# A change to a kernel

A Trainium2 kernel in Tile. Each change is traced through the code before it is run; then its result is given, and at the end why.

## The inputs

From the reference program:

~~~python
D_MODEL = 1024
BATCH = 1
SEQ = 2048
DEPTH = 1
N_META = 16
SSM_WIDTH = D_MODEL // 2
SSM_GROUP = 16
SSM_GROUPS = SSM_WIDTH // SSM_GROUP
SSM_STATE = 64
MLSTM_WIDTH = D_MODEL // 2
MLSTM_HEADS = 4
MLSTM_HEAD_DIM = MLSTM_WIDTH // MLSTM_HEADS
MLSTM_CHUNK = 64
QK_CONV = 4
FFN_DIM = 2816
FFN_CONV = 3
NORM_EPS = 1e-6
PAD_LOG_INPUT_GATE = -1e4
IN_WIDTHS = (SSM_WIDTH, MLSTM_WIDTH, MLSTM_WIDTH, MLSTM_WIDTH, MLSTM_WIDTH, MLSTM_HEADS, MLSTM_HEADS, D_MODEL, D_MODEL)
IN_SPLITS = tuple(int(s) for s in np.cumsum(IN_WIDTHS)[:-1])
N_IN = int(sum(IN_WIDTHS))
kernel_name = 'hybrid_s5_mlstm_gated_trunk'
~~~

The reference program's inputs, by name, type and shape:

~~~text
x: float32 [1, 2048, 1024]
meta_tokens: float32 [16, 1024]
g_mix_pre: float32 [1, 1024]
g_mix_post: float32 [1, 1024]
w_in: float32 [1, 1024, 4616]
b_gates: float32 [1, 8]
ssm_lambda_re: float32 [1, 32, 64]
ssm_lambda_im: float32 [1, 32, 64]
ssm_b_re: float32 [1, 32, 64, 16]
ssm_b_im: float32 [1, 32, 64, 16]
ssm_c_re: float32 [1, 32, 16, 64]
ssm_c_im: float32 [1, 32, 16, 64]
ssm_d: float32 [1, 32, 16]
ssm_log_dt: float32 [1, 32]
w_ssm_glu: float32 [1, 512, 512]
w_qk_conv: float32 [1, 4, 1024]
b_qk_conv: float32 [1, 1024]
g_head_norm: float32 [1, 512]
w_branch_ssm: float32 [1, 512, 1024]
w_branch_mlstm: float32 [1, 512, 1024]
w_out: float32 [1, 1024, 1024]
g_ffn_pre: float32 [1, 1024]
g_ffn_post: float32 [1, 1024]
w_ffn_gate: float32 [1, 1024, 2816]
w_ffn_up: float32 [1, 1024, 2816]
w_ffn_conv: float32 [1, 3, 2816]
b_ffn_conv: float32 [1, 2816]
w_ffn_down: float32 [1, 2816, 1024]
~~~

## The kernel

This version passes the check below. Parts that the changes do not touch are left out, as marked.

~~~python
import math
from contextlib import ExitStack
import concourse.bass as bass
import concourse.tile as tile
from concourse import mybir
from concourse._compat import with_exitstack
from concourse.masks import make_identity
F32 = mybir.dt.float32
F32R = mybir.dt.float32r
I32 = mybir.dt.int32
AF = mybir.ActivationFunctionType
ALU = mybir.AluOpType
# ... lines 13 to 15 left out
NM = 16
D = 1024
KD = 8
FF = 2816
NF = 22
# ... lines 21 to 24 left out
PS_BUFS = {"mm": 2, "ac": 4, "tp": 2}
# ... lines 26 to 29 left out
        self.pl, self.prefix, self.bufs = pl, prefix, bufs
    def tile(self, shape, dt, tag, name):
        return self.pl.tile(shape, dt, tag=self.prefix + tag, name=name, bufs=self.bufs)
def tok_tiles():
    yield 0, 0, NM
    for i in range(16):
        yield i + 1, NM + 128 * i, 128
# ... lines 37 to 46 left out
):
    nc = tc.nc
    S, V, G, P, T = nc.scalar, nc.vector, nc.gpsimd, nc.sync, nc.tensor
    def pool(stack, name, bufs=1, side=None, space=None):
# ... lines 51 to 53 left out
        if space is not None:
# ... lines 55 to 71 left out
    y_d = dp.tile([NF, 128, 2048], F32, name="y_d")
    s_d = dp.tile([8, 4, 128, 11, 128], F32, name="s_d")
    wt_d = dp.tile([2, 4, 128, 11, 256], F32, name="wt_d")
    yo_d = dp.tile([16, 128, 512], F32, name="yo_d")
# ... lines 76 to 84 left out
    S.activation(neghalf[:, 1:2], neghalf[:, 0:1], AF.Copy)
    def bcast_row(dst, src_row):
        P.dma_start(out=dst, in_=src_row.partition_broadcast(dst.shape[0]))
    def rstd_of(pl, ssq, rows, n, scale):
        ms = pl.tile([128, n], F32, tag="ms", name="ms")
        V.tensor_scalar(ms[:rows], ssq[:rows], scale, EPS, ALU.mult, ALU.add)
        rs = pl.tile([128, n], F32, tag="rs", name="rs")
        G.tensor_tensor(rs[:rows], ms[:rows], neghalf[:rows, :n], ALU.pow)
        return rs
# ... lines 94 to 98 left out
        P.dma_start(out=g3, in_=g_ffn_pre)
        P.dma_start(out=cwf, in_=conv_f)
        P.dma_start(out=cbf, in_=b_f)
    def norm_rows(t, pl, t0, rows, post=None):
        xt, hs = t[:, 0:D], t[:, D:2 * D]
        if post is None:
# ... lines 105 to 116 left out
        rs = rstd_of(pl, ssq, rows, 1, 1.0 / D)
        V.tensor_scalar(hs[:rows], xt[:rows], rs[:rows], None, ALU.mult)
    def norm_cols(t, t0, rows):
# ... lines 120 to 122 left out
        for q in range(8 // per):
            tp = pst("tp", [128, per, rows])
            for j in range(per):
                k = q * per + j
                T.transpose(tp[:, j, :], hs[:rows, k * 128:(k + 1) * 128], ident[:rows, :rows])
            ks = slice(q * per, q * per + per)
            V.tensor_tensor(hr[:, ks, :rows], tp, g3[:, ks].unsqueeze(2).to_broadcast([128, per, rows]), ALU.mult)
        P.dma_start(out=h2_d[:, :, t0:t0 + rows], in_=hr[:, :, :rows])
    def split_w(pl, ws, n, scale=1.0):
        wh = pl.tile([128, n], F32R, tag="wh", name="wh")
        wl = pl.tile([128, n], F32R, tag="wl", name="wl")
        S.activation(wh, ws, AF.Copy, scale=scale)
# ... lines 135 to 139 left out
    def load_w(pl, src, n, scale=1.0):
        ws = pl.tile([128, n], F32, tag="ws", name="ws")
        P.dma_start(out=ws, in_=src)
# ... lines 143 to 146 left out
    def mm3(ps, lh, ll, rh, rl, first, last):
        T.matmul(out=ps, lhsT=lh, rhs=rh, start=first, stop=False)
        T.matmul(out=ps, lhsT=lh, rhs=rl, start=False, stop=False)
        T.matmul(out=ps, lhsT=ll, rhs=rh, start=False, stop=last)
    def mm3x(ps, lh, ll, rh, rl, first, last):
        T.matmul(out=ps, lhsT=lh, rhs=rh, start=first, stop=False, skip_group_check=True)
# ... lines 153 to 158 left out
    def pst(tag, shape):
        return psp.tile(shape, F32, tag=tag, name=tag, bufs=PS_BUFS[tag])
# ... lines 161 to 171 left out
    tiles = list(tok_tiles())
    with ExitStack() as phV:
# ... lines 174 to 177 left out
        P.dma_start(out=g1, in_=g_mix_pre)
        vh1 = [dw.tile([128, D], F32R, tag="wh", name="vh1") for _ in range(2)]
        vl1 = [dw.tile([128, D], F32R, tag="wl", name="vl1") for _ in range(2)]
# ... lines 181 to 183 left out
        def split(hi, lo, w):
            S.activation(hi, w, AF.Copy)
            V.tensor_tensor(lo, w, hi.bitcast(F32), ALU.subtract)
        def v_weights(k):
# ... lines 188 to 190 left out
            split(vh0[:, k:k + 2, 8:264], vl0[:, k:k + 2, 8:264], ws[:, :, 0:256])
            v1 = lambda t: t[k // 4].rearrange("p (k n) -> p k n", k=4)[:, k % 4:k % 4 + 2]
            split(v1(vh1), v1(vl1), ws[:, :, 256:512])
        def h_piece(c0, n, k0, nk):
            xs = ap_.tile([128, 576], F32, tag="xs", name="xs", bufs=3)[:, :nk * n].rearrange("p (k c) -> p k c", k=nk)
            P.dma_start(out=xs, in_=h0_t[k0 * 128:(k0 + nk) * 128, c0:c0 + n].rearrange("(k p) c -> p k c", k=nk))
            for i in range(nk):
                k = k0 + i
                dh, dl = hTh[:, k, c0:c0 + n], hTl[:, k, c0:c0 + n]
                S.activation(dh, xs[:, i], AF.Copy, scale=g1[:, k:k + 1])
# ... lines 201 to 209 left out
        def v_tile(i, t0, rows):
            R = slice(0, rows)
            p0 = pst("mm", [128, 264])
            p1 = pst("ac", [128, 256])
# ... lines 214 to 218 left out
            S.activation(ev[R, 0:264], p0[R], AF.Copy, scale=RS[R, i:i + 1])
# ... lines 220 to 225 left out
        P.dma_start(out=wg, in_=w_g.rearrange("(k p) n -> p k n", k=KD))
        split(vh0[:, :, 0:8], vl0[:, :, 0:8], wg)
# ... lines 228 to 233 left out
        for c in range(5):
# ... lines 235 to 238 left out
            while ti < 17 and tiles[ti][1] + tiles[ti][2] <= end:
# ... lines 240 to 243 left out
        tpr = pst("tp", [17, 128])
# ... lines 245 to 247 left out
        P.dma_start(out=rs_d, in_=rsr)
        bcast_row(rb[:, 0:NM], rs_d[0:1, 0:NM])
        P.dma_start(out=rb[:, NM:L], in_=rs_d[1:17, :].rearrange("a t -> (a t)").partition_broadcast(128))
    def v_round(pl, dst, src):
        V.tensor_scalar(dst, src, MAGIC, None, ALU.add)
        V.tensor_scalar(dst, dst, MAGIC, None, ALU.subtract)
    def v_exp(pl, xin, n, pre):
# ... lines 255 to 271 left out
        for src in (n1, nn):
            V.tensor_scalar(src, src, 127.0, 8388608.0, ALU.add, ALU.mult)
            ii = t("ii", I32)
            V.tensor_copy(ii, src)
# ... lines 276 to 304 left out
    def dense_tiles(m, pieces=TN, tags=("mm",)):
        wh, wl = load_w(dw, w_m[m], D)
        for i, (n0, n) in enumerate(pieces):
            ps = pst(tags[i % len(tags)], [128, n])
            for k in range(KD):
                mm3(ps, wh[:, k], wl[:, k], hTh[:, k, n0:n0 + n], hTl[:, k, n0:n0 + n], k == 0, k == KD - 1)
            yield n0, n, ps
    TG = [(NM - 2 + 410 * i, 410) for i in range(5)]
    def dense_gate(m, pl, dst):
        for n0, n, ps in dense_tiles(m, TG):
# ... lines 315 to 317 left out
            P.dma_start(out=dst[:, n0:n0 + n], in_=ev[:, :n])
    def dense_u(m, pl):
        for n0, n, ps in dense_tiles(28 + m, [(344 * i, 344) for i in range(6)], ("ac", "mm")):
            if n0 % 1032 == 0:
                ut = pl.tile([128, 8, 129], F32, tag="ut", name="ut")
            c0 = (n0 % 1032) // 8
            V.tensor_tensor(ut[:, :, c0:c0 + 43], ps.rearrange("p (c j) -> p j c", j=8),
# ... lines 325 to 330 left out
    def ssm(pl):
        def load_blk(blk):
# ... lines 333 to 336 left out
            for dst, src in ((wi, win_d), (tt, tt_d), (w1, wo1_d)):
                P.dma_start(out=dst.rearrange("p g c -> p (g c)"), in_=src[blk])
# ... lines 339 to 343 left out
        for blk in range(8):
            wi, tt, w1, et, ug = nxt
            for g in range(4):
# ... lines 347 to 360 left out
                vp = pst("ac", [128, C8])
                T.matmul(out=vp, lhsT=wi[:, g, :], rhs=ug[:, g, :])
                vs = pl.tile([128, C8], F32, tag="vs", name="vs")
                S.activation(vs[0:64], vp[64:128], AF.Copy)
                S.activation(vs[64:128], vp[0:64], AF.Copy)
# ... lines 366 to 376 left out
                S.activation(xs[0:64, 1:C8], xr[64:128, 0:C8 - 1], AF.Copy)
                S.activation(xs[64:128, 1:C8], xr[0:64, 0:C8 - 1], AF.Copy)
                V.tensor_tensor(xs[:, 1:C8], xs[:, 1:C8], ssf[:, 0:C8 - 1], ALU.mult)
                V.tensor_tensor(xc[:, 1:C8], xc[:, 1:C8], xs[:, 1:C8], ALU.subtract)
                yp = pst("ac", [128, C8])
# ... lines 382 to 384 left out
                S.activation(yo, yp, AF.Copy)
# ... lines 386 to 388 left out
    def dense_qk(m, pl, wt, bt):
        prev = None
        for n0, n, ps in dense_tiles(m):
            buf = pl.tile([128, 3 + 414], F32, tag="buf", name="buf", bufs=3)
            if prev is None:
# ... lines 394 to 406 left out
    def mlstm(pl):
# ... lines 408 to 411 left out
        for c, t0, rows in tok_tiles():
# ... lines 413 to 424 left out
            sp_ = pst("ac", [rows, 4, rows])
# ... lines 426 to 432 left out
            tp = pst("tp", [rows, 4, 128])
            for h in range(4):
                T.transpose(tp[:, h, :], kt[:, h, R], ident)
            kw = pl.tile([128, 4, 128], F32, tag="kw", name="kw")
            V.tensor_tensor(kw[R], tp, colv(W_t)[R].unsqueeze(2).to_broadcast([rows, 4, 128]), ALU.mult)
            if cst is not None:
# ... lines 439 to 443 left out
            dn = pl.tile([128, 4], F32, tag="dn", name="dn")
            junk = pl.tile([128, 128], F32, tag="junk", name="junk")
            tots = []
            for hp_ in range(2):
                tot = pst("ac", [rows, 2, 129])
                for i in range(2):
                    h = hp_ * 2 + i
                    T.matmul(out=tot[:, i, :], lhsT=arg[R, h, R], rhs=vt[R, h, :], start=True, stop=cst is None)
                    if cst is not None:
                        T.matmul(out=tot[:, i, :], lhsT=qs[:, h, R], rhs=cst[:, h, :], start=False, stop=True)
                S.activation(dn[R, hp_ * 2:hp_ * 2 + 2], tot[:, :, 128], AF.Abs)
# ... lines 455 to 457 left out
                tots.append(tot)
            V.tensor_tensor(dn[R], dn[R], colv(EM_t)[R], ALU.max)
            V.reciprocal(dn[R], dn[R])
            ms = pl.tile([128, 4], F32, tag="ms", name="ms")
            V.tensor_tensor(ms[R], dn[R], dn[R], ALU.mult)
            V.tensor_tensor(ms[R], ms[R], ssq[R], ALU.mult)
            V.tensor_scalar(ms[R], ms[R], 1.0 / 128, EPS, ALU.mult, ALU.add)
            rs = pl.tile([128, 4], F32, tag="rs", name="rs")
            G.tensor_tensor(rs[R], ms[R], neghalf[R, 0:4], ALU.pow)
            V.tensor_tensor(rs[R], rs[R], dn[R], ALU.mult)
            yb = pl.tile([128, 512], F32, tag="yb", name="yb")
            for h in range(4):
                V.scalar_tensor_tensor(yb[R, h * 128:(h + 1) * 128], tots[h // 2][:, h % 2, 0:128], rs[R, h:h + 1],
                                       ghb[R, h * 128:(h + 1) * 128], ALU.mult, ALU.mult)
            P.dma_start(out=yb_d[t0:t0 + rows, :], in_=yb[R])
            if c < 16:
                cn = pl.tile([128, 4, 129], F32, tag="cst", name="cst")
                for hp_ in range(2):
                    cp = pst("ac", [128, 2, 129])
# ... lines 477 to 479 left out
                    if cst is None:
# ... lines 481 to 499 left out
    with ExitStack() as phG:
# ... lines 501 to 527 left out
        for r0, c0, c1 in ((128, 1, 17), (NM, 0, 1)):
            V.scalar_tensor_tensor(lf[:r0, :, c0:c1], f3[:r0, :, c0:c1], 0.0, q3[:r0, :, c0:c1], ALU.min,
                                   ALU.subtract)
            V.tensor_copy(li[:r0, :, c0:c1], gb_[:r0, 0:4, c0:c1])
        tpr = pst("tp", [68, 2, 128])
# ... lines 533 to 544 left out
        tpc = pst("tp", [1, 2, 68])
# ... lines 546 to 562 left out
        dm = pst("ac", [128, 2, 68])
# ... lines 564 to 566 left out
        mc = pst("ac", [68, 2])
# ... lines 568 to 577 left out
        P.dma_start(out=nmx_d, in_=nmx)
        em = gw.tile([68, 128], F32, name="em")
        V.tensor_tensor(em, b, mx, ALU.add)
        S.activation(em, em, AF.Exp, scale=-1.0)
        V.tensor_scalar(em, em, QK_GAIN, None, ALU.mult)
        wr = gw.tile([68, 128], F32, name="wr")
        S.activation(wr, A, AF.Exp, bias=nmE)
        tb = pst("tp", [128, 3, 68])
# ... lines 586 to 592 left out
    with ExitStack() as phS:
# ... lines 594 to 597 left out
        P.dma_start(out=lre, in_=lam_re)
        P.dma_start(out=lim, in_=lam_im)
        P.dma_start(out=ldt, in_=log_dt)
# ... lines 601 to 624 left out
        def powers(pl, Xc, Xs, top):
            n = 1
            while n < top:
# ... lines 628 to 662 left out
        den, t1, t2 = t32("den"), t32("t1"), t32("t2")
        V.tensor_tensor(den, lre, lre, ALU.mult)
        V.tensor_tensor(t1, lim, lim, ALU.mult)
        V.tensor_tensor(den, den, t1, ALU.add)
        V.reciprocal(den, den)
        zre, zim = t32("zre"), t32("zim")
        V.tensor_tensor(t1, nr, lre, ALU.mult)
        V.tensor_tensor(t2, abi, lim, ALU.mult)
        V.tensor_tensor(t1, t1, t2, ALU.add)
        V.tensor_tensor(zre, t1, den, ALU.mult)
        V.tensor_tensor(t1, abi, lre, ALU.mult)
        V.tensor_tensor(t2, nr, lim, ALU.mult)
        V.tensor_tensor(t1, t1, t2, ALU.subtract)
        V.tensor_tensor(zim, t1, den, ALU.mult)
# ... lines 677 to 689 left out
        for dst, src in ((Bt, sb), (Bs, sb_sw), (Ct, sc), (Cs, sc_sw)):
            P.dma_start(out=dst, in_=src)
# ... lines 692 to 705 left out
        P.dma_start(out=dcol[112:128, :], in_=ssm_d)
        dd = big("dd", "x2")
        V.tensor_tensor(dd, bc(dcol), ident[:, 112:128].unsqueeze(1).to_broadcast([128, 32, 16]), ALU.mult)
        for blk in range(8):
# ... lines 710 to 715 left out
            def comb(dst, pa, ca, pb, cb, eng):
                tmp = sw.tile(shp, F32, tag="cmb", name="cmb")
                eng.tensor_tensor(dst, pa, ca, ALU.mult)
                eng.tensor_tensor(tmp, pb, cb, ALU.mult)
                eng.tensor_tensor(dst, dst, tmp, ALU.subtract)
# ... lines 721 to 725 left out
            tpw = pst("tp", [128, 4, 128])
            kp = pst("ac", [128, 4, 16])
# ... lines 728 to 732 left out
            S.activation(wi, tpw.rearrange("p g c -> p (g c)"), AF.Copy)
# ... lines 734 to 737 left out
            if blk % 2:
                tps = []
                for hf in range(2):
                    tps.append(pst("ac", [128, 4, 128]))
# ... lines 742 to 745 left out
                for b2 in range(2):
                    ttt = sw.tile([128, 4, 16, 8], F32, tag="ttt", name="ttt")
                    for hf in range(2):
                        S.activation(ttt[:, :, :, hf * 4:hf * 4 + 4],
                                     tps[hf].rearrange("p j (b g h) -> p b g h j", b=2, g=4)[:, b2], AF.Copy)
# ... lines 751 to 762 left out
        P.dma_start(out=wt, in_=conv_qk)
        P.dma_start(out=bt, in_=b_qk)
# ... lines 765 to 770 left out
    def mk_tile(dt=F32):
        return mk.tile([128, 4 * 520], dt, tag="mk", name="mk", bufs=3)
# ... lines 773 to 775 left out
    for b in range(4):
# ... lines 777 to 780 left out
        blkC.append((ts, n, pieces, rowt))
    ya = {}
    def tr4(src, t0, rows):
        yt = cz.tile([128, 520], F32, tag="ya", name="yt", bufs=2)[:, :512]
        P.dma_start(out=yt[:rows], in_=src[t0:t0 + rows, :])
        tp = pst("tp", [128, 4, rows])
        for j in range(4):
            T.transpose(tp[:, j, :], yt[:rows, j * 128:(j + 1) * 128], ident[:rows, :rows])
        return tp
    def front_a(b):
        cs, nc_ = (1, 65) if b == 0 else (2 + 64 * b, 64)
        if b % 2:
            yaT, yah, yal = t4(0).bitcast(F32), t4(1), t4(2)
        else:
            yaT, yah, yal = (mk_tile(d).rearrange("p (m w) -> p m w", m=4) for d in (F32, F32R, F32R))
        w = 8 * nc_
        for m in range(4):
# ... lines 798 to 802 left out
            S.activation(yah[:, m, :w], yaT[:, m, :w], AF.Copy)
# ... lines 804 to 819 left out
    def t4(i):
        return c1.tile([128, 4, 514], F32R, tag=f"t{i}", name=f"t{i}")
    yb2, y2 = {}, {}
    def glu(b):
        ts, n, pieces, rowt = blkC[b]
        yaT, yah, yal = ya[b]
        y2h, y2l = t4(4), t4(5)
        for m in range(4):
# ... lines 828 to 830 left out
            for p0, pn in pieces:
                ps = pst("mm", [128, pn])
# ... lines 833 to 837 left out
                S.activation(y2h[:, m, p0:p0 + pn], tg[:, :pn], AF.Copy)
                V.tensor_tensor(y2l[:, m, p0:p0 + pn], tg[:, :pn], y2h[:, m, p0:p0 + pn].bitcast(F32), ALU.subtract)
        y2[b] = (y2h, y2l)
    def front_b(b):
        ts, n, pieces, rowt = blkC[b]
        ybh, ybl = t4(6), t4(7)
        for c0, rows in rowt:
            cl = slice(c0, c0 + rows)
            ot = cz.tile([128, 4, 128], F32, tag="ot", name="ot", bufs=3)
            P.dma_start(out=ot[:, :, :rows], in_=o_d[:, :, ts + c0:ts + c0 + rows].rearrange("m p t -> p m t"))
            tp = tr4(yb_d, ts + c0, rows)
            V.scalar_tensor_tensor(ot[:, :, :rows], ot[:, :, :rows], 1.0, tp, ALU.add, ALU.mult)
            S.activation(ybh[:, :, cl], ot[:, :, :rows], AF.Copy)
            V.tensor_tensor(ybl[:, :, cl], ot[:, :, :rows], ybh[:, :, cl].bitcast(F32), ALU.subtract)
        yb2[b] = (ybh, ybl)
    mg = {}
    def branches(b):
# ... lines 855 to 857 left out
        mh, ml = [t4(8), t4(9)], [t4(10), t4(11)]
        for m in range(8):
# ... lines 860 to 864 left out
            for p0, pn in pieces:
                pc = slice(p0, p0 + pn)
                pb = pst("mm", [128, pn])
# ... lines 868 to 870 left out
                pa = pst("ac", [128, pn])
# ... lines 872 to 876 left out
                S.activation(mhm, gat[:, 0, pc], AF.Copy)
# ... lines 878 to 881 left out
    def out_proj(b):
# ... lines 883 to 885 left out
        for nh in range(2):
            pss = {}
            for i, (c0, rows) in enumerate(rowt):
                pss[i] = pst("mm" if rows == 2 else "ac", [rows, 512])
            for k in range(KD):
                if k % 2 == 0:
                    ws = dw.tile([128, D], F32, tag="ws", name="ws")
                    P.dma_start(out=ws.rearrange("p (k n) -> p k n", k=2),
                                in_=w_out[k * 128:(k + 2) * 128, nh * 512:(nh + 1) * 512].rearrange(
# ... lines 895 to 897 left out
                for i, (c0, rows) in enumerate(rowt):
                    mm3(pss[i], mh[k // 4][:, k % 4, c0:c0 + rows], ml[k // 4][:, k % 4, c0:c0 + rows], wh, wl,
                        k == 0, k == KD - 1)
            for i, (c0, rows) in enumerate(rowt):
                o = cp.tile([128, 512], F32, tag="o0", name="o0", bufs=OB)
                if b == 3 and nh and i % 2:
                    V.tensor_copy(o[:rows], pss[i])
                else:
                    S.activation(o[:rows], pss[i], AF.Copy)
                os_[i, nh] = o
                if b == 3:
                    P.dma_start(out=o3_d[i * 128:(i + 1) * 128, nh * 512:(nh + 1) * 512], in_=o)
        op[b] = os_
    def out_post(b, i):
        ts, n, pieces, rowt = blkC[b]
        c0, rows = rowt[i]
        o2 = [op[b][i, nh] for nh in range(2)]
        ssq = cp.tile([128, 2], F32, tag="ssq2", name="ssq2", bufs=4)
        for nh in range(2):
            jk = cp.tile([128, 512], F32, tag="jk", name="jk", bufs=2)
            S.activation(jk[:rows], o2[nh][:rows], AF.Square, accum_out=ssq[:rows, nh:nh + 1])
        sq = cp.tile([128, 1], F32, tag="sq", name="sq", bufs=4)
        V.tensor_tensor(sq[:rows], ssq[:rows, 0:1], ssq[:rows, 1:2], ALU.add)
        rs = rstd_of(cp, sq, rows, 1, 1.0 / D)
        src = meta[14:16, :] if rows == 2 else x[ts + c0 - NM:ts + c0 - NM + rows, :]
        for hh in range(2):
            cs_ = slice(hh * 512, hh * 512 + 512)
            xt = cp.tile([128, 512], F32, tag="xh", name="xh", bufs=3)
            P.dma_start(out=xt[:rows], in_=src[:, cs_])
            o = o2[hh]
            V.scalar_tensor_tensor(o[:rows], o[:rows], rs[:rows], g2b[:rows, cs_], ALU.mult, ALU.mult)
            V.tensor_tensor(o[:rows], o[:rows], xt[:rows], ALU.add)
            P.dma_start(out=h1_d[ts + c0:ts + c0 + rows, cs_], in_=o[:rows])
    def norm_block(b, pl):
        for c0, rows in blkC[b][3]:
            t = mk_tile()
            norm_rows(t, pl, blkC[b][0] + c0, rows)
            norm_cols(t, blkC[b][0] + c0, rows)
    WX = (514, 512)
    def op_load(p, hf, half):
        w = WX[p]
        t = mk_tile()[:, 0:4 * w].rearrange("p (k c) -> p k c", k=2)
        ks = slice(4 * half + 2 * hf, 4 * half + 2 * hf + 2)
        if p == 0:
            G.memset(t[:, :, 0:2], 0.0)
            P.dma_start(out=t[:, :, 2:2 * w], in_=h2_d[:, ks, 14:14 + 2 * w - 2])
        else:
            P.dma_start(out=t, in_=h2_d[:, ks, 1040:1040 + 2 * w])
        return t[:, :, 0:w], t[:, :, w:2 * w]
    def op_split(op, p, hf, src):
        hi, lo = (o[:, 2 * hf:2 * hf + 2, 0:WX[p]] for o in op)
        S.activation(hi, src, AF.Copy)
        V.tensor_tensor(lo, src, hi.bitcast(F32), ALU.subtract)
    def ops_first(p):
        op = {n: (t4(2 * i), t4(2 * i + 1)) for i, n in enumerate((1, 6, 2, 7))}
        for hf in range(2):
            b11, b12 = op_load(p, hf, 0)
            op_split(op[1], p, hf, b11)
            b21, b22 = op_load(p, hf, 1)
            V.tensor_tensor(b11, b12, b11, ALU.subtract)
            V.tensor_tensor(b12, b22, b12, ALU.subtract)
            V.tensor_tensor(b22, b22, b11, ALU.subtract)
            op_split(op[6], p, hf, b22)
            op_split(op[2], p, hf, b21)
            op_split(op[7], p, hf, b12)
        return op
    def ops_second(p, op, last):
        op.update({5: (t4(8), t4(9)), 4: (t4(10), t4(11)), 3: last()})
        for hf in range(2):
            b11, b12 = op_load(p, hf, 0)
            b21, b22 = op_load(p, hf, 1)
            V.tensor_tensor(b11, b12, b11, ALU.subtract)
            op_split(op[5], p, hf, b11)
            V.tensor_tensor(b12, b22, b11, ALU.subtract)
            V.tensor_tensor(b21, b21, b12, ALU.subtract)
            op_split(op[4], p, hf, b21)
            op_split(op[3], p, hf, b22)
    def sums_piece(hf):
        t1, t2 = (mk_tile()[:, 0:2048].rearrange("p (k c) -> p k c", k=2) for _ in range(2))
        for t, k0 in ((t1, 2 * hf), (t2, 4 + 2 * hf)):
            P.dma_start(out=t, in_=h2_d[:, k0:k0 + 2, 1040:2064])
        b11, b12, b21, b22 = t1[:, :, 0:512], t1[:, :, 512:1024], t2[:, :, 0:512], t2[:, :, 512:1024]
        V.tensor_tensor(b11, b12, b11, ALU.subtract)
        V.tensor_tensor(b12, b22, b12, ALU.subtract)
# ... lines 982 to 987 stand in the diff
        src = {1: h2_d[:, 0:4, 1040:1552], 2: h2_d[:, 4:8, 1040:1552], 3: h2_d[:, 4:8, 1552:2064],
               5: t13_d[:, :, 0:512], 7: t13_d[:, :, 512:1024], 4: t42_d[:, :, 0:512], 6: t42_d[:, :, 512:1024]}[n]
        t = mk_tile()[:, 0:2048].rearrange("p (k c) -> p k c", k=4)
        P.dma_start(out=t, in_=src)
        op[n] = tiles
        for hf in range(2):
            op_split(op[n], 1, hf, t[:, 2 * hf:2 * hf + 2])
    def down_weight_sums(nh, k):
        kn = min(2, 11 - k)
        t = mk_tile()[:, 0:kn * 1024].rearrange("p (k b n) -> p k b n", k=kn, b=4)
        for h in range(2):
# ... lines 999 to 1019 stand in the diff
    def weight_op(out_, n, pl, tag, src):
        t = pl.tile([128, 2, 512], F32R, tag=tag, name=f"w{n}")
        S.activation(t[:, 0], src, AF.Copy)
        V.tensor_tensor(t[:, 1], src, t[:, 0].bitcast(F32), ALU.subtract)
        out_[n] = t.rearrange("p a (k f) -> p a k f", k=4)
    def weights_first(m, s):
        wg = dw.tile([128, D], F32, tag="ws", name="wg")
        P.dma_start(out=wg, in_=w_gate[m])
        wu = dw.tile([128, D], F32, tag="ws", name="wu")
        P.dma_start(out=wu, in_=w_up[m])
        a11, a12, a21, a22 = wg[:, 0:512], wg[:, 512:D], wu[:, 0:512], wu[:, 512:D]
        out_ = {}
        s1, s2, s3 = s
        weight_op(out_, 1, dw, "wh", a11)
        V.tensor_tensor(s1, a21, a22, ALU.add)
        V.tensor_tensor(s2, s1, a11, ALU.subtract)
        weight_op(out_, 6, dw, "wh", s2)
        weight_op(out_, 2, dw, "wl", a12)
        V.tensor_tensor(s3, a11, a21, ALU.subtract)
        weight_op(out_, 7, dw, "wl", s3)
        return out_, s1, s2, a11, a12, a21, a22
    ffn_constants()
    glu(0)
    front_b(0)
    posts = lambda b: [lambda i=i: out_post(b, i) for i in range(len(blkC[b][3]))]
    for b in range(4):
        done = branches(b)
        if b < 3:
            front_a(b + 1)
            front_b(b + 1)
        else:
            for j in range(2):
                norm_block(j, Small(cr, "n", 2))
        if b:
            with tc.issue_after(done.ins):
                for f in posts(b - 1):
                    f()
        out_proj(b)
        if b < 3:
            glu(b + 1)
    op0 = ops_first(0)
    w0 = weights_first(0, [cz.tile([128, 520], F32, tag="ya", name="s", bufs=2)[:, 0:512] for _ in range(2)]
                       + [cz.tile([128, 512], F32, tag="ot", name="s", bufs=3)])
    phC.close()
    if stop == "C":
        return
    phD = ExitStack()
    hq = pool(phD, "hq", side="right")
    def q4(i):
        return hq.tile([128, 4, 514], F32R, tag=f"q{i}", name=f"q{i}")
    phX = ExitStack()
    du = pool(phX, "du")
    dx = pool(phX, "dx")
    dsm = Small(dx, "n", 2)
    def weights(m):
        return weights_first(m, [du.tile([128, 512], F32, tag=f"s{i}", name=f"s{i}") for i in (1, 2, 3)])
    def weights_second(out_, s1, s2, a11, a12, a21, a22):
        weight_op(out_, 5, dx, "w5", s1)
        weight_op(out_, 4, dx, "w4", a22)
        s4 = du.tile([128, 512], F32, tag="s3", name="s4")
        V.tensor_tensor(s4, a12, s2, ALU.subtract)
        weight_op(out_, 3, dx, "w3", s4)
        return out_
    def ffn_unit(p, m, op, wt, then=None):
        w = WX[p]
        gp_ = du.tile([128, 1028], F32, tag="gp", name="gp")
        if p:
            G.tensor_copy(gp_[:, 2:4], halo[:, m])
        x0 = 0 if p == 0 else 4
        ups = []
        def piece(p0, pn):
            def prod(ps, n, first):
                for k in range(4):
                    mm3x(ps, wt[n][:, 0, k], wt[n][:, 1, k], op[n][0][:, k, p0:p0 + pn], op[n][1][:, k, p0:p0 + pn],
                         first and k == 0, k == 3)
            A, B = pst("ac", [128, pn]), pst("mm", [128, pn])
            u1 = du.tile([128, 512], F32, tag="u1", name="u1", bufs=2)[:, 0:pn]
            u2 = dx.tile([128, 512], F32, tag="u2", name="u2", bufs=2)[:, 0:pn]
            u3 = dx.tile([128, 512], F32, tag="u3", name="u3", bufs=2)[:, 0:pn]
            prod(A, 1, True)
            S.activation(u1, A, AF.Copy)
            yield
            prod(B, 6, True)
            V.tensor_tensor(u2, B, u1, ALU.add)
            yield
            prod(A, 2, False)
            S.activation(gp_[:, x0 + p0:x0 + p0 + pn], A, AF.Copy)
            yield
            prod(B, 7, False)
            V.tensor_tensor(u3, B, u1, ALU.add)
            yield
            C = pst("ac", [128, pn])
            prod(C, 5, True)
            V.tensor_tensor(u3, C, u3, ALU.add)
            yield
            prod(B, 4, False)
            V.tensor_tensor(u1, B, u1, ALU.add)
            yield
            prod(C, 3, False)
            V.tensor_tensor(gp_[:, x0 + w + p0:x0 + w + p0 + pn], C, u2, ALU.add)
            ups.append((x0 + p0 - 4, u1, pn))
            ups.append((x0 + w + p0 - 4, u3, pn))
            yield
        if p == 0:
            for _ in zip(piece(0, 258), piece(258, 256)):
                pass
        else:
            for _ in piece(0, 512):
                pass
        if then:
            then()
        if p == 0:
            G.tensor_copy(halo[:, m], gp_[:, 1026:1028])
        xe = x0 + w - 4
        for o0, o1 in ((0, xe), (xe, 1024)):
            c = dx.tile([128, 514], F32, tag="cc", name="cc", bufs=3)[:, 0:o1 - o0]
            S.activation(c, gp_[:, o0 + 2:o1 + 2], AF.Identity, scale=cwf[:, m, 0:1], bias=cbf[:, m:m + 1])
            for j in (1, 2):
                V.scalar_tensor_tensor(c, gp_[:, o0 + 2 + j:o1 + 2 + j], cwf[:, m, j:j + 1], c, ALU.mult, ALU.add)
            S.activation(c, c, AF.Gelu_apprx_tanh)
            for at, u, pn in ups:
                a, e = max(at, 0), at + pn
                if o0 <= a and e <= o1:
                    V.tensor_tensor(c[:, a - o0:e - o0], c[:, a - o0:e - o0], u[:, a - at:pn], ALU.mult)
            P.dma_start(out=y_d[m, :, p * 1024 + o0:p * 1024 + o1], in_=c)
    s1, s2 = (du.tile([128, 512], F32, tag=f"s{i}", name=f"s{i}") for i in (1, 2))
    V.tensor_tensor(s1, w0[5], w0[6], ALU.add)
    V.tensor_tensor(s2, s1, w0[3], ALU.subtract)
    wt = weights_second(w0[0], s1, s2, *w0[3:])
# ... lines 1149 to 1154 stand in the diff
            op_again(n, op1, (t4(2 * i), t4(2 * i + 1)))
    for m in range(NF):
        if m:
            wt = weights_second(*weights(m))
        if 1 <= m < 9:
            b, c0, rows = late[m - 1]
            if m == 5:
                post = mk_tile()
# ... lines 1163 to 1175 stand in the diff
    op_again(5, op1, (t4(8), t4(9)))
    op_again(4, op1, (t4(10), t4(11)))
    op_again(3, op1, (q4(0), q4(1)))
    ORDER = (1, 6, 2, 7, 5, 4, 3)
    wmain, wrest = {}, {}
    def down_src(nh, n, k0, k1):
        if n in (1, 2, 3):
            r0 = 11 * (n > 1)
            c0 = nh * 512 + 256 * (n == 3)
            return w_down[(r0 + k0) * 128:(r0 + k1) * 128, c0:c0 + 256].rearrange("(k p) n -> p k n", k=k1 - k0)
# ... lines 1186 to 1277 stand in the diff
        V.tensor_tensor(u2, B, u1, ALU.add)
        prod(A, 2, False)
        done(0, 0, A)
        prod(B, 7, False)
        V.tensor_tensor(u3, B, u1, ALU.add)
        C = pst("ac", [128, 256])
        prod(C, 5, True)
        V.tensor_tensor(c[2], C, u3, ALU.add)
        done(1, 1, c[2])
        prod(B, 4, False)
        V.tensor_tensor(c[1], B, u1, ALU.add)
        done(1, 0, c[1])
        if nh:
            finish(tl[1], o[1])
        prod(C, 3, False)
        V.tensor_tensor(c[0], C, u2, ALU.add)
        done(0, 1, c[0])
        if nh:
# ... lines 1296 to 1342 stand in the diff
    import numpy as np
    a = {k: np.asarray(v) for k, v in i.items()}
    w = a["w_in"][0]
    kt = lambda m: np.ascontiguousarray(m.reshape(8, 128, -1).transpose(1, 0, 2))
    def stat(mat, k):
        n = mat.shape[1] // 128
        return mat.reshape(k, 128, n, 128).transpose(2, 1, 0, 3).reshape(n, 128, k * 128)
    u, q, kk, v, o = (w[:, j * 512:(j + 1) * 512] for j in range(5))
    gates, ga, gb = w[:, 2560:2568], w[:, 2568:3592], w[:, 3592:4616]
    rep = lambda p: np.concatenate([p, p], axis=0)
    st = lambda p, s: np.concatenate([p, s], axis=0)
    bre, bim = (a[n][0].transpose(1, 0, 2) for n in ("ssm_b_re", "ssm_b_im"))
    cre, cim = (a[n][0].transpose(2, 0, 1) for n in ("ssm_c_re", "ssm_c_im"))
    row = lambda n: a[n].reshape(1, -1)
    conv = lambda c, n: c.reshape(c.shape[0], n, 128).transpose(2, 1, 0)
    return {
        "x": a["x"][0],
        "meta": a["meta_tokens"],
        "h0_t": np.concatenate([a["meta_tokens"], a["x"][0]], axis=0).T,
        "g_mix_pre": a["g_mix_pre"].reshape(8, 128).T,
        "g_mix_post": row("g_mix_post"),
        "w_v": v,
        "w_g": gates,
        "w_m": stat(np.concatenate([q, kk, o, ga, gb, u], axis=1), 8),
        "b_gates": row("b_gates"),
        "lam_re": rep(a["ssm_lambda_re"][0].T),
        "lam_im": rep(a["ssm_lambda_im"][0].T),
        "log_dt": np.repeat(a["ssm_log_dt"], 128, axis=0),
        "sb": st(bre, bim),
        "sb_sw": st(bim, bre),
        "sc": st(cre, cim),
        "sc_sw": st(cim, cre),
        "ssm_d": a["ssm_d"][0].T,
        "w_glu": stat(a["w_ssm_glu"][0], 4).reshape(2, 2, 128, 512).transpose(0, 2, 1, 3).reshape(2, 128, 1024),
        "conv_qk": conv(a["w_qk_conv"][0], 8),
        "b_qk": a["b_qk_conv"].reshape(8, 128).T,
        "g_head": row("g_head_norm"),
        "w_ba": np.concatenate([stat(a["w_branch_mlstm"][0], 4), stat(a["w_branch_ssm"][0], 4)], axis=2),
        "w_out": a["w_out"][0],
        "g_ffn_pre": a["g_ffn_pre"].reshape(8, 128).T,
        "g_ffn_post": row("g_ffn_post"),
        "w_gate": stat(a["w_ffn_gate"][0], 8),
        "w_up": stat(a["w_ffn_up"][0], 8),
        "conv_f": conv(a["w_ffn_conv"][0], NF),
        "b_f": a["b_ffn_conv"].reshape(NF, 128).T,
        "w_down": a["w_ffn_down"][0],
    }
def kernel(**inputs):
    import numpy as _np
    import concourse.bacc as _bacc
    import concourse.tile as _tile
    from concourse import mybir as _mybir
    from concourse.bass_utils import run_bass_kernel_spmd as _run
    nc = _bacc.Bacc("TRN2", target_bir_lowering=False, num_devices=1)
    arrays, args = {}, []
    for name, a in layouts(inputs).items():
        a = _np.ascontiguousarray(a)
        arrays[f"in_{name}_dram"] = a
        args.append(nc.dram_tensor(f"in_{name}_dram", a.shape, _mybir.dt.from_np(a.dtype), kind="ExternalInput").ap())
    args.append(nc.dram_tensor("out_0_dram", (2048, 1024), _mybir.dt.float32, kind="ExternalOutput").ap())
    with _tile.TileContext(nc, schedule_with_timeline_sim=True) as tc:
        mixer_ffn_kernel(tc, *args)
    r = _run(nc, [arrays], core_ids=[0])
    return r.results[0]["out_0_dram"].reshape(1, 2048, 1024)
~~~

## The check

Each version is built for the chip and then run in the instruction-level simulator with its race detector on. The run must end, and the outputs must be finite and agree with the reference within bounds. A version can fail by a data race, a semaphore race, a deadlock, NaN or inf, wrong values, a read of memory that it has not written, or a refusal by the build. The simulator fills memory that was never written with NaN and refuses most reads of bytes that still belong to an earlier tile. Tile gives a tile its slot at its first write; tiles of one tag take their slots in the order in which the code first writes them, while other ready work may be reordered; a deadlock over slots is found when the kernel is built. The race detector takes semaphore waits and drains, with what follows from them, as order. Queue order serves between TensorE's matmuls and transposes, except in the row-tile case below; on another engine it does not order a compute instruction's write after an earlier compute instruction's read, whatever the distance. It also counts as data races, when nothing orders them, two engines on one PSUM bank and 32-partition quadrant, reads included; two matmuls from different row tiles of one tiling mode into one bank and quadrant; and two Pool instructions in which different Q7 cores both read or both write the same 16 partitions, the cores being counted from each operand's start partition. A wait on an engine's compute instruction covers its earlier compute instructions. Most reads of SBUF or PSUM bytes last written under another tensor's name are refused, padding included.

## Change 1, to the kernel above

~~~diff
--- before.py
+++ after.py
@@ -982,6 +982,7 @@
         yield
         V.tensor_tensor(b22, b22, b11, ALU.subtract)
         V.tensor_tensor(b21, b21, b22, ALU.subtract)
+        yield
         for t, d in ((t1, t13_d), (t2, t42_d)):
             P.dma_start(out=d[:, 2 * hf:2 * hf + 2, :], in_=t)
     def op_again(n, op, tiles):
@@ -999,21 +1000,26 @@
             r0 = (k + 11 * h) * 128
             P.dma_start(out=t[:, :, 2 * h:2 * h + 2].rearrange("p k b n -> p k (b n)"),
                         in_=w_down[r0:r0 + kn * 128, nh * 512:(nh + 1) * 512].rearrange("(k p) n -> p k n", k=kn))
+        yield
         b11, b12, b21, b22 = (t[:, :, b] for b in range(4))
         V.tensor_tensor(b11, b12, b11, ALU.subtract)
         V.tensor_tensor(b12, b22, b12, ALU.subtract)
         V.tensor_tensor(b22, b22, b11, ALU.subtract)
         V.tensor_tensor(b21, b21, b22, ALU.subtract)
+        yield
         for b in range(4):
             P.dma_start(out=wt_d[nh, b, :, k:k + kn, :], in_=t[:, :, b])
-    def down_input_sums(p, m, t1, t2):
-        for h, t in ((0, t1), (1, t2)):
-            P.dma_start(out=t, in_=y_d[m + 11 * h, :, p * 1024:(p + 1) * 1024])
-        a11, a21, a12, a22 = t1[:, 0:512], t1[:, 512:1024], t2[:, 0:512], t2[:, 512:1024]
+    def down_input_sums(p, m):
+        t = mk_tile()[:, 0:2048]
+        for h in range(2):
+            P.dma_start(out=t[:, h * 1024:h * 1024 + 1024], in_=y_d[m + 11 * h, :, p * 1024:(p + 1) * 1024])
+        yield
+        a11, a21, a12, a22 = (t[:, i * 512:i * 512 + 512] for i in range(4))
         V.tensor_tensor(a22, a21, a22, ALU.add)
         V.tensor_tensor(a21, a11, a21, ALU.subtract)
         V.tensor_tensor(a11, a22, a11, ALU.subtract)
         V.tensor_tensor(a12, a12, a11, ALU.subtract)
+        yield
         for i, a in enumerate((a11, a21, a12, a22)):
             P.dma_start(out=s_d[p * 4:p * 4 + 4, i, :, m, :].rearrange("j p t -> p j t"),
                         in_=a.rearrange("p (j t) -> p j t", j=4))
@@ -1149,6 +1155,16 @@
     ops_second(0, op0, lambda: (q4(0), q4(1)))
     late = [(2, c0, rows) for c0, rows in blkC[2][3]] + [(3, c0, rows) for c0, rows in blkC[3][3]]
     sums, post, nxt, op1 = None, None, [], {}
+    wsum, piece_at = list(range(12)), [None]
+    def piece_turn(new):
+        if piece_at[0]:
+            next(piece_at[0], None)
+        piece_at[0] = new
+        if new:
+            next(new)
+    def piece_sums():
+        if piece_at[0]:
+            next(piece_at[0])
     def turn():
         nxt.append(weights(0))
         for i, n in enumerate((1, 6, 2, 7)):
@@ -1163,13 +1179,16 @@
                 bcast_row(post[:, 0:D], g_mix_post)
             t = mk_tile()
             norm_rows(t, dsm, blkC[b][0] + c0, rows, post)
-        elif 10 <= m < 18 and m % 2 == 0:
-            if m % 4 == 2:
-                sums = sums_piece((m - 10) // 4)
-            next(sums, None)
-        if 9 <= m < 21:
-            down_weight_sums((m - 9) // 6, (m - 9) % 6 * 2)
+        elif 9 <= m < 14:
+            if sums:
+                next(sums, None)
+            if m in (9, 12):
+                sums = sums_piece(m // 12)
+                next(sums)
+        w_piece = wsum.pop(0) if 1 <= m < 5 or 14 <= m < 22 else None
+        piece_turn(None if w_piece is None else down_weight_sums(w_piece // 6, w_piece % 6 * 2))
         ffn_unit(0, m, op0, wt, turn if m == NF - 1 else None)
+        piece_sums()
         if 1 <= m < 9:
             norm_cols(t, blkC[b][0] + c0, rows)
     wt = weights_second(*nxt[0])
@@ -1186,92 +1205,116 @@
         return wt_d[nh, {5: 0, 7: 1, 4: 2, 6: 3}[n], :, k0:k1, :]
     def places(n):
         i = ORDER.index(n)
-        wmain[n] = (t4(2 * i), t4(2 * i + 1)) if i < 6 else (q4(0), q4(1))
-    def main_split(n, k0, src):
-        hi, lo = (t[:, k0 // 2:k0 // 2 + 2, 0:512] for t in wmain[n])
-        S.activation(hi, src, AF.Copy)
-        V.tensor_tensor(lo, src, hi.bitcast(F32), ALU.subtract)
+        pair = (t4(2 * i), t4(2 * i + 1)) if i < 6 else (q4(0), q4(1))
+        wmain[n] = [t.rearrange("p a b -> p (a b)")[:, 0:2048] for t in pair]
+    def split(hi, lo, raw):
+        S.activation(hi, raw, AF.Copy)
+        V.tensor_tensor(lo, raw, hi.bitcast(F32), ALU.subtract)
+    def main_split(n, h, raw):
+        split(*(t[:, h * 1024:h * 1024 + 1024] for t in wmain[n]), raw)
     def turn_down():
-        for n in ORDER[:5]:
+        for n in ORDER[:6]:
             t = mk_tile()[:, 0:2048]
             P.dma_start(out=t.rearrange("p (k n) -> p k n", k=8), in_=down_src(0, n, 0, 8))
             places(n)
-            for k in (0, 4):
-                main_split(n, k, t[:, k * 256:k * 256 + 1024].rearrange("p (a n) -> p a n", a=2))
+            for h in range(2):
+                main_split(n, h, t[:, h * 1024:h * 1024 + 1024])
     for m in range(NF):
         if m:
             wt = weights_second(*weights(m))
-        i = m - 1 if m < 12 else m - 13
-        if i >= 0 and i < (11 if m < 12 else 9):
-            t = mk_tile()
-            down_input_sums(int(m > 12), i, t[:, 0:1024], t[:, 1024:2048])
+        i = m - 1 if m < 12 else m - 12
+        piece_turn(down_input_sums(int(m >= 12), i) if m else None)
         ffn_unit(1, m, op1, wt, turn_down if m == NF - 1 else None)
+        piece_sums()
+    piece_turn(None)
     phX.close()
     phM.close()
     phW.close()
     if stop == "D":
         return
     dn = pool(ctx, "dn")
+    PR = [(nh, j, n) for nh in range(2) for j in range(8) for n in ORDER]
+    raw_of, st_of = {}, {}
     def raw_tile():
-        return dn.tile([128, 1408], F32, tag="raw", name="raw", bufs=2)
-    turn_ = [0]
-    def stationary(j, n):
-        raw = raw_tile()
-        src3 = raw.rearrange("p (m t) -> p m t", m=11)
+        return dn.tile([128, 1408], F32, tag="raw", name="raw", bufs=3)
+    def st_load(i):
+        if i >= len(PR):
+            return
+        nh, j, n = PR[i]
+        raw_of[i] = raw_tile()
+        dst = raw_of[i].rearrange("p (m t) -> p m t", m=11)
         if n in (1, 2, 4):
             c0 = j // 4 * 1024 + j % 4 * 128 + 512 * (n == 4)
             m0 = 11 * (n != 1)
-            P.dma_start(out=src3, in_=y_d[m0:m0 + 11, :, c0:c0 + 128].rearrange("m p t -> p m t"))
+            P.dma_start(out=dst, in_=y_d[m0:m0 + 11, :, c0:c0 + 128].rearrange("m p t -> p m t"))
         else:
-            P.dma_start(out=src3, in_=s_d[j, {6: 0, 7: 1, 3: 2, 5: 3}[n]])
+            P.dma_start(out=dst, in_=s_d[j, {6: 0, 7: 1, 3: 2, 5: 3}[n]])
+    turn_ = [0]
+    def st_split(i):
+        if i >= len(PR):
+            return
         turn_[0] += 1
         st = dn.tile([128, 2, 1408], F32R, tag=f"st{turn_[0] % 2}", name="st")
-        S.activation(st[:, 0], raw, AF.Copy)
-        V.tensor_tensor(st[:, 1], raw, st[:, 0].bitcast(F32), ALU.subtract)
-        return st.rearrange("p a (m t) -> p a m t", m=11)
-    def rest_tile(n):
-        wrest[n] = dn.tile([128, 2, 768], F32R, tag=f"x{n}", name=f"x{n}")
-    def rest_split(nh, n):
+        split(st[:, 0], st[:, 1], raw_of.pop(i))
+        st_of[i] = st.rearrange("p a (m t) -> p a m t", m=11)
+    def main_piece(nh, n, h):
+        raw = raw_tile()[:, 0:1024]
+        P.dma_start(out=raw.rearrange("p (k n) -> p k n", k=4), in_=down_src(nh, n, 4 * h, 4 * h + 4))
+        if h == 0:
+            places(n)
+        main_split(n, h, raw)
+    def rest_piece(nh, n):
         raw = raw_tile()[:, 0:768]
         P.dma_start(out=raw.rearrange("p (k n) -> p k n", k=3), in_=down_src(nh, n, 8, 11))
-        rest_tile(n)
-        S.activation(wrest[n][:, 0], raw, AF.Copy)
-        V.tensor_tensor(wrest[n][:, 1], raw, wrest[n][:, 0].bitcast(F32), ALU.subtract)
-    def main_piece(nh, n, k0):
-        raw = raw_tile()[:, 0:1024]
-        P.dma_start(out=raw.rearrange("p (k n) -> p k n", k=4), in_=down_src(nh, n, k0, k0 + 4))
-        if k0 == 0:
-            places(n)
-        main_split(n, k0, raw.rearrange("p (a n) -> p a n", a=2))
+        wrest[n] = dn.tile([128, 2, 768], F32R, tag=f"x{n}", name=f"x{n}")
+        split(wrest[n][:, 0], wrest[n][:, 1], raw)
+    def last_sums():
+        t1, t2 = (raw_tile()[:, 0:1024] for _ in range(2))
+        for h, t in ((0, t1), (1, t2)):
+            P.dma_start(out=t, in_=y_d[10 + 11 * h, :, 1024:2048])
+        a11, a21, a12, a22 = t1[:, 0:512], t1[:, 512:1024], t2[:, 0:512], t2[:, 512:1024]
+        V.tensor_tensor(a22, a21, a22, ALU.add)
+        V.tensor_tensor(a21, a11, a21, ALU.subtract)
+        V.tensor_tensor(a11, a22, a11, ALU.subtract)
+        V.tensor_tensor(a12, a12, a11, ALU.subtract)
+        for i, a in enumerate((a11, a21, a12, a22)):
+            P.dma_start(out=s_d[4:8, i, :, 10, :].rearrange("j p t -> p j t"),
+                        in_=a.rearrange("p (j t) -> p j t", j=4))
     def moving(n, part, k):
         if k < 8:
-            return wmain[n][part][:, k // 2, k % 2 * 256:k % 2 * 256 + 256]
+            return wmain[n][part][:, k * 256:k * 256 + 256]
         return wrest[n][:, part, (k - 8) * 256:(k - 7) * 256]
     def half_gains(nh):
         g = dn.tile([128, 512], F32, tag="g4", name="g4")
         bcast_row(g, g_ffn_post[:, nh * 512:(nh + 1) * 512])
         return g
     sq4 = {}
-    def down_unit(nh, j, g4, before):
+    later = []
+    def down_unit(nh, j, g4):
         tl = (j // 4 * 8 + j % 4, j // 4 * 8 + j % 4 + 4)
-        o = [dn.tile([128, 512], F32, tag="o", name="o", bufs=3) for _ in range(2)]
+        o = [dn.tile([128, 512], F32, tag="o", name="o", bufs=3) for _ in range(2)][::-1]
         if nh == 0:
             for t in tl:
                 sq4[t] = dn.tile([128, 4], F32, tag=f"sq{t}", name="sq4")
         def prod(ps, n, first):
-            for f in before.get(n, ()):
+            i = PR.index((nh, j, n))
+            st_load(i + 3)
+            for f in before(i):
                 f()
-            st = stationary(j, n)
+            st_split(i + 1)
+            st = st_of.pop(i)
             for k in range(11):
                 mm3x(ps, st[:, 0, k], st[:, 1, k], moving(n, 0, k), moving(n, 1, k), first and k == 0, k == 10)
+            if n in (1, 3):
+                while later:
+                    later.pop(0)()
         def done(row, col, src):
             dst = o[row][:, col * 256:col * 256 + 256]
-            jk = dn.tile([128, 256], F32, tag="jk", name="jk")
+            jk = pst("tp", [128, 256])
             S.activation(jk, src, AF.Square, accum_out=sq4[tl[row]][:, nh * 2 + col:nh * 2 + col + 1])
             V.tensor_tensor(dst, src, g4[:, col * 256:col * 256 + 256], ALU.mult)
         A, B = pst("ac", [128, 256]), pst("mm", [128, 256])
-        u1, u2, u3 = (dn.tile([128, 256], F32, tag=f"u{i}", name=f"u{i}") for i in (1, 2, 3))
-        c = [o[0][:, 256:512], o[1][:, 0:256], o[1][:, 256:512]]
+        c = u2, u1, u3 = [o[0][:, 256:512], o[1][:, 0:256], o[1][:, 256:512]]
         prod(A, 1, True)
         S.activation(u1, A, AF.Copy)
         prod(B, 6, True)
@@ -1296,47 +1339,49 @@
             finish(tl[0], o[0])
         else:
             for t, ot in zip(tl, o):
-                P.dma_start(out=yo_d[t], in_=ot)
+                later.append(lambda t=t, ot=ot: P.dma_start(out=yo_d[t], in_=ot))
     def finish(t, o1):
         sm = dn.tile([128, 1], F32, tag="sm", name="sm", bufs=2)
         V.tensor_reduce(out=sm, in_=sq4[t], op=ALU.add, axis=mybir.AxisListType.X)
         rs = rstd_of(Small(dn, "r", 2), sm, 128, 1, 1.0 / D)
-        o0 = dn.tile([128, 512], F32, tag="o", name="o0", bufs=3)
-        P.dma_start(out=o0, in_=yo_d[t])
-        for hh, src in ((0, o0), (1, o1)):
+        y0 = dn.tile([128, 512], F32, tag="y0", name="y0")
+        P.dma_start(out=y0, in_=yo_d[t])
+        for hh, src in ((1, o1), (0, y0)):
             cs_ = slice(hh * 512, hh * 512 + 512)
-            ht = dn.tile([128, 512], F32, tag="ht", name="ht", bufs=2)
+            ht = dn.tile([128, 512], F32, tag="ht", name="ht")
             P.dma_start(out=ht, in_=h1_d[NM + t * 128:NM + (t + 1) * 128, cs_])
-            V.scalar_tensor_tensor(ht, src, rs, ht, ALU.mult, ALU.add)
-            P.dma_start(out=out[t * 128:(t + 1) * 128, cs_], in_=ht)
-    ORDER_ALL = ORDER
-    def late_main(n):
-        for k0 in (0, 4):
-            main_piece(0, n, k0)
-    first = {n: [lambda n=n: rest_split(0, n)] for n in ORDER}
-    for n in ORDER[5:]:
-        first[n].insert(0, lambda n=n: late_main(n))
-    def late_sums(m):
-        down_input_sums(1, m, raw_tile()[:, 0:1024], raw_tile()[:, 0:1024])
-    def second(n):
-        return [lambda: main_piece(1, n, 0), lambda: main_piece(1, n, 4), lambda: rest_split(1, n)]
-    todo = [f for n in ORDER for f in second(n)]
-    cut = [0, 0, 1, 3, 5, 6, 8, 9, 12, 14, 16, 18, 20, 21]
-    for j in range(8):
-        if j == 0:
-            g4 = half_gains(0)
-            before = first
-        elif j == 7:
-            before = {n: todo[cut[i - 1] if i else 0:cut[i]] for i, n in enumerate(ORDER)}
-        else:
-            before = {}
-        down_unit(0, j, g4, before)
-        if j in (1, 2):
-            late_sums(8 + j)
-    g4 = half_gains(1)
-    for j in range(8):
-        before = {n: todo[cut[6 + i]:cut[7 + i]] for i, n in enumerate(ORDER)} if j == 0 else {}
-        down_unit(1, j, g4, before)
+            V.scalar_tensor_tensor(src, src, rs, ht, ALU.mult, ALU.add)
+            later.append(lambda cs_=cs_, src=src: P.dma_start(out=out[t * 128:(t + 1) * 128, cs_], in_=src))
+    first_i, last_i = PR.index((0, 7, 1)), PR.index((1, 0, 1))
+    def before(i):
+        nh, j, n = PR[i]
+        f = []
+        if i < 6:
+            q = ORDER[i + 1]
+            f = [lambda: rest_piece(0, q)]
+            if i in (3, 4):
+                f.append(lambda: main_piece(0, 3, i - 3))
+        elif i in (9, ):
+            f = [last_sums]
+        elif first_i < i < last_i + 7:
+            f = second[cut[i - first_i - 1]:cut[i - first_i]]
+        return f
+    second = [f for n in ORDER for f in (lambda n=n: main_piece(1, n, 0), lambda n=n: main_piece(1, n, 1),
+                                         lambda n=n: rest_piece(1, n))]
+    cut = [0, 0, 2, 3, 5, 6, 8, 9, 12, 14, 16, 18, 21, 21]
+    st_load(0)
+    st_split(0)
+    st_load(1)
+    st_load(2)
+    rest_piece(0, 1)
+    g4 = half_gains(0)
+    for nh in range(2):
+        if nh:
+            g4 = half_gains(1)
+        for j in range(8):
+            down_unit(nh, j, g4)
+    while later:
+        later.pop(0)()
     phD.close()
     phH.close()
 def layouts(i):
~~~

### Trace

1. Hunks in diff order.
   - `sums_piece`: second `yield` before the stores to `t13_d`/`t42_d`.
   - `down_weight_sums`: becomes a generator (load, sums, store to `wt_d`) on one `mk` tile.
   - `down_input_sums`: likewise, makes its own `mk` tile, stores to `s_d`.
   - New `wsum`, `piece_at`, `piece_turn`, `piece_sums`.
   - FFN loop p=0: sums driven at `9 <= m < 14`; weight pieces at m 1–4 and 14–21.
   - `wmain` flattened to 2048 columns; `turn_down` covers six operands.
   - FFN loop p=1: input sums in turns.
   - Down phase: `raw` bufs 3, `st_load(i + 3)`/`st_split(i + 1)`, `last_sums`, a new `before`.
   - `done`: `jk` moves to PSUM tag `tp`; u1–u3 alias the `o` tiles.
   - `finish`: stores deferred in `later`, new `y0` tile.

2. Does each weight piece get all its stages? `down_weight_sums` has two yields: first `next` loads, second does the V sums, third stores. `piece_turn(new)` gives the old piece its third advance, then `next(new)`; `piece_sums` gives the second. m=1 takes piece 0, m=4 piece 3; m=5 passes None and stores piece 3. m=14 takes piece 4, m=21 piece 11. The loop at p=1, m=0 calls `piece_turn(None)` and stores piece 11. That is 4 + 8 = 12 pieces, `// 6` and `% 6 * 2` giving nh 0..1 and k 0..10. Coverage of `wt_d` is complete.

3. Do three `mk` slots suffice? At m=2 piece 0 is unstored, the norm tile takes a second slot, and piece 1 is written only after piece 0's stores. At m=5 the unstored piece 3, `post` and the norm tile make three; the norm tile of m=4 ended with its `norm_cols`. From m=6 only `post` and one norm tile live. Nothing needs a fourth.

4. Does `sums_piece` get all its stages? Its body is printed whole: two loads, `V.tensor_tensor(b11, b12, b11, ...)`, `V.tensor_tensor(b12, b22, b12, ...)`, `yield`, two more subtracts, the new `yield`, then `P.dma_start(out=d[:, 2 * hf:2 * hf + 2, :], in_=t)`. The store therefore needs a third `next`. By hand:
   - m=9: `sums` is None; `sums_piece(9 // 12)` is hf 0, first advance.
   - m=10: second advance, stops at the new yield.
   - m=11: third advance, stores k planes 0:2 of both tensors, and the default None absorbs the end.
   - m=12: the exhausted generator returns None; `sums_piece(1)`, first advance.
   - m=13: second advance, V subtracts done, stopped at the new yield.
   - m=14: `9 <= m < 14` is false, so there is no advance.

   Does anything else advance `sums`? `piece_turn` and `piece_sums` touch only `piece_at[0]`. `turn` runs `nxt.append(weights(0))` and the four `op_again` calls. The second FFN loop does not name `sums`. The stores for hf=1 are never issued.

5. Who reads those planes? `turn` runs at m = 21 and calls `op_again` for n in (1, 6, 2, 7). Number 6 reads `t42_d[:, :, 512:1024]` and number 7 reads `t13_d[:, :, 512:1024]`, through `t = mk_tile()[:, 0:2048].rearrange("p (k c) -> p k c", k=4)`, thus all four k planes. Planes 2 and 3 would come from hf=1. Does another line write them? The only printed writer is the loop over `((t1, t13_d), (t2, t42_d))`, with `2 * hf:2 * hf + 2`. With hf=0 alone, planes 2:4 hold nothing written. The first bad read is number 6, since 1 reads `h2_d`. The same occurs later for n = 5 and 4.

6. Was the former schedule complete? It made hf 0 at m=10 and finished it at m=12, then hf 1 at m=14 and finished at m=16; one yield needed two advances. The new yield needs three, and the second piece has only m=12 and m=13. The count is short by one.

7. Input sums: p=0 uses i = m-1 for m 1..11, giving 0..10; p=1 uses i = m-12 for m 12..21, giving 0..9. At m=12 the reads are `y_d[0]` and `y_d[11]`, the latter written at m=11. Row 10 of `s_d[4:8]` comes from `last_sums` at i=9, and its first reader is j=4, product index 28 or later. These are covered.

8. Raw tiles: at product 0, `st_load(3)` leaves 1, 2, 3 live, and `rest_piece` wants a fourth of three slots before the line `st_split(1)`. Does this lock? `st_split(1)` needs only raw 1 and its `st` slot, not the rest piece, so it may go ahead and free the slot. In `last_sums` the second tile needs split 11, which needs raw 11 and the matmuls of product 9; neither needs `last_sums`. No cycle appears.

9. `o` tiles: the `yo_d` stores in `later` flush after the matmuls of n=1, before `S.activation(u1, A, AF.Copy)` writes the new tile, so three slots turn over. `c[0]`, `c[1]`, `c[2]` are updated elementwise in place at equal ranges. `jk` in PSUM is 256 fp32, half a bank, written by ScalarE as a 4-byte dtype, which the Trainium skill's PSUM page permits.

10. Replacing weights: at first_i+2, `second[0:2]` rewrites operand 1, last used at first_i. At first_i+7, nine entries are done where three are needed; at first_i+13, 21 of 21. This holds.

11. Weighing: the missing third advance of `sums_piece(1)` is fixed in the Python trace, so it is met on every schedule, inside `turn` at m=21, before any down-phase code. No race or cycle was found ahead of it. The forecast is a read of never-written DRAM in `t42_d` planes 2:4; NaN downstream would be its consequence if the read itself were let through.

Verdict before the run: it reads memory that it has not written, or goes out of bounds (chance of passing: 3 in 100).

### Result

The version produced NaN or inf.

~~~text
NonfiniteError: t42_d_70 has 131072 nan elements, 50%
~~~

## Trying a fix

Steps 4 to 6 found it: `sums_piece(1)` stops at its new second yield. The message's t42_d is the tensor in step 5's read for number 6, 128 x 4 x 512 = 262144 elements; its 131072 NaN, 50%, are planes 2:4. A third advance at m=14 supplies the stores.

~~~diff
--- before.py
+++ after.py
@@ -1180,5 +1180,5 @@
             t = mk_tile()
             norm_rows(t, dsm, blkC[b][0] + c0, rows, post)
-        elif 9 <= m < 14:
+        elif 9 <= m < 15:
             if sums:
                 next(sums, None)
~~~

At m=14 the branch now advances `sums` a third time, issuing the hf=1 stores to both tensors well before `turn` reads them at m=21. These stores come before `piece_turn` makes weight piece 4, so the two sums tiles and that piece fit three `mk` slots. No tile is added. A fault in the down phase that this one hid remains the main risk; its slot order and replacement counts appear sound. Chance of passing: 88 in 100.

The patched version passed the check.

The run confirms that the advance at m=14 issues the missing stores and that the slots and the down phase pass the check; the patched version was not run on a chip. The patch cures the fault and gives up no part of the change. Starting the second piece at m=11, as `if m in (9, 11):` with `sums_piece(m // 11)`, would also give it three advances by m=13; no run tested that.

## Why change 1 failed

The rule comes from the code: a generator with two `yield`s needs three advances to run what follows the second. Before the change `sums_piece` had one `yield`, and each instance got its two advances, at m=10 and 12 and at m=14 and 16, so all four planes were stored before `turn`. A chip would be harmed too: operands 6, 7, 5 and 4 would take leftover DRAM contents (not run).

The trace in hindsight. Step 4 decided it by counting advances, and step 5 named the right reader and planes. The run reported the fault as NaN, which step 11 had mentioned only as a consequence of the unwritten read.

Step 3 is false in "From m=6 only `post` and one norm tile live". `post` and the norm tiles end at m=8, and `sums_piece` takes two `mk` tiles at m=9 and again at m=12. From m=14 each weight piece takes one as well. Its bound of three still holds, and with the patch too: at m=14 the two sums tiles and weight piece 4 make three, and the sums stores are issued before weight piece 5 is made at m=15.

The patched version keeps the down-phase code, so its build and simulator pass settle the slot doubt of step 8 and raise no objection to steps 9 and 10; about the chip they settle nothing.

To carry over. When a `yield` is added to a generator that a loop advances by hand, count the advances of every instance, the last one included, and confirm that the stores after the final `yield` are issued before the first reader.
